# A change to a kernel

A Trainium2 kernel in raw Bass. Each change is traced through the code before it is run; then its result is given, and at the end why.

## The inputs

From the reference program:

~~~python
D_MODEL = 1024
BATCH = 1
SEQ = 512
DEPTH = 2
GRID_W = 64
CHUNK = 128
EPS = 1e-6
MIX_WIDTH = D_MODEL
RET_HEADS = 8
RET_DH = (MIX_WIDTH // 2) // RET_HEADS
RET_WIDTH = RET_HEADS * RET_DH
ROPE_BASE = 10000.0
NA_HEADS = 8
NA_DH = (MIX_WIDTH // 2) // NA_HEADS
NA_WIDTH = NA_HEADS * NA_DH
NA_WIN_R = 8
NA_WIN_C = 16
NA_QBLK = 16
AB_IN_DIM = 4 * RET_WIDTH + 3 * NA_WIDTH
SSD_INNER = 2 * D_MODEL
SSD_HEADDIM = 64
SSD_HEADS = SSD_INNER // SSD_HEADDIM
SSD_GROUPS = 4
SSD_HPG = SSD_HEADS // SSD_GROUPS
SSD_STATE = 128
SSD_CONV = 5
SSD_XBC = SSD_INNER + 2 * SSD_GROUPS * SSD_STATE
SSD_IN_DIM = SSD_INNER + SSD_XBC + 2 * SSD_HEADS
FFN_DIM = 2816
FFN_CONV = 3
N_EVEN = (DEPTH + 1) // 2
N_ODD = DEPTH // 2
CHUNK_2 = 64
N_MIXERS = 4
N_A = len(range(0, DEPTH, N_MIXERS))
N_B = len(range(1, DEPTH, N_MIXERS))
N_C = len(range(2, DEPTH, N_MIXERS))
N_D = len(range(3, DEPTH, N_MIXERS))
Q_BLOCK = 128
MLA_HEADS = 16
MLA_NOPE = 64
MLA_ROPE = 32
MLA_V = 64
def setup_inputs(seed=0):
    out = dict(first_inputs(seed))
    for name, value in second_inputs(seed + 1).items():
        if name != "x":
            out[name + "_2"] = value
    return out
def setup_inputs(seed=0):
    import zlib
    import numpy as np
    out = dict(_drawn_inputs(seed))
    spreads = {}
    factors = {'c_conv_b': 2.952,
     'norm_mix_2': 6.07,
     'norm_ffn_2': 3.682,
     'mla_q_norm_2': 8.0,
     'mla_kv_norm_2': 8.0,
     'mla_q_gain_2': 8.0,
     'mla_k_gain_2': 8.0,
     'mlstm_head_norm_2': 8.0}
    for name, (base, spread) in spreads.items():
        noise = np.random.default_rng([zlib.crc32(name.encode()), seed]).standard_normal(out[name].shape)
        drawn = base * np.exp(spread * noise) if base else spread * noise
        out[name] = __import__('jax').numpy.asarray(drawn.astype(out[name].dtype))
    for name, factor in factors.items():
        out[name] = (out[name] * factor).astype(out[name].dtype)
    return out
~~~

## The kernel

This version passes the check below. Parts that the changes do not touch are left out, as marked.

~~~python
import math
from contextlib import ExitStack
import numpy as np
import concourse.bass as bass
from concourse import mybir
F32 = mybir.dt.float32
F32R = mybir.dt.float32r
ALU = mybir.AluOpType
ACT = mybir.ActivationFunctionType
AX = mybir.AxisListType
P = 128
SEQ = 512
DM = 1024
KT = DM // P
NT = SEQ // P
EPS = 1e-6
HD = 64
BLOCK = 8 * P
RET_HEADS = 8
NA_HEADS = 8
GRID_W = 64
ROWS = SEQ // GRID_W
WIN_R, WIN_C, QBLK = 8, 16, 16
# ... lines 24 to 26 left out
MLA_HEADS, MLA_QK, MLA_NOPE, MLA_ROPE = 16, 96, 64, 32
# ... lines 28 to 37 left out
NEG = -1e30
# ... lines 39 to 42 left out
FIRST = {}
_at = 0
for _name, _n in STREAM:
    FIRST[_name] = _at
# ... lines 47 to 58 left out
TABLES = {"base": [("ident", P), ("ones", P)],
# ... lines 60 to 62 left out
TABLE_WORDS = {k: sum(n for _, n in v) for k, v in TABLES.items()}
RPB_READ = 48 * 15
# ... lines 65 to 97 left out
class At:
    def __init__(self, base, r=None, step=4):
        self.base, self.r, self.step = base, r, step
    def __add__(self, k):
        return At(self.base + k, self.r, self.step)
    def half(self):
        return At(self.base // 2, self.r, self.step // 2)
    def quarter(self):
        return At(self.base // 4, self.r, self.step // 4)
    def value(self, mult=1, plus=0):
        b = self.base * mult + plus
        return b if self.r is None else self.r * (self.step * mult) + b
def tiles(eng, lo, hi, group=4):
# ... lines 111 to 118 left out
def build(nc, A, stop=None):
    with ExitStack() as ctx:
        sems = {}
        def sem(name):
            if name not in sems:
                sems[name] = ctx.enter_context(nc.semaphore(name))
            return sems[name]
# ... lines 126 to 128 left out
        def place(name, n, dt=F32, at=None):
            if at is None:
                at = top[0]
                top[0] += (n + 7) // 8 * 8
            assert at + n <= words, (name, at, n, words)
            return nc.alloc_sbuf_tensor_at(name, [P, n], dt, offset=base_byte + 4 * at), at
        xT, _ = place("xT", KT * SEQ)
        wraw, w_at = place("wraw", 4 * BLOCK)
        wlo, _ = place("wlo", 4 * BLOCK, F32R, at=w_at)
        whi, _ = place("whi", 4 * BLOCK, F32R)
        hnhi, hn_at = place("hnhi", KT * SEQ, F32R)
        hnlo, _ = place("hnlo", KT * SEQ, F32R)
        ahi, a_at = place("ahi", 2 * SEQ, F32R)
        alo, _ = place("alo", 2 * SEQ, F32R)
        mT, m_at = place("mT", KT * SEQ)
# ... lines 144 to 150 stand in the diff
        over_hn, _ = place("over_hn", 2 * KT * SEQ, at=hn_at)
# ... lines 152 to 157 stand in the diff
        ident, ones = base_t[:, 0:P], base_t[:, P:2 * P]
        bank = [ctx.enter_context(nc.psum_tensor(f"bank{i}", [P, SEQ], F32)) for i in range(8)]
        def tile(m, lo=0, hi=P):
            if isinstance(m, At):
                if m.r is None:
# ... lines 163 to 166 left out
        def col(name, i=0, lo=0, hi=P):
            if isinstance(i, At):
                if i.r is not None:
                    return cols[lo:hi, bass.ds(i.value(1, COL[name]), 1)]
                i = i.base
            return cols[lo:hi, COL[name] + i:COL[name] + i + 1]
        def xt(m):
            return xT[:, m * SEQ:(m + 1) * SEQ]
        def mt(m):
            return mT[:, m * SEQ:(m + 1) * SEQ]
# ... lines 177 to 194 left out
        def ordered(name):
            steps = [0]
            def step(eng, instruction):
                steps[0] += 1
                instruction.then_inc(sem(name), 1)
                eng.wait_ge(sem(name), steps[0])
            return step
        act_order, dve_order = ordered("act_order"), ordered("dve_order")
        def extra(b):
            return 5 * PAIRS * sum(b >= FIRST[f"mlp_down{f}"] for f in range(2))
# ... lines 205 to 209 left out
        def sp_stream(sp):
            sp_load(sp, At(2))
            sp_load(sp, At(3))
            rows, query = FIRST["c_in"] + 17, FIRST["mla_q"]
            for i in map(At, range(4, 32)):
                sp.wait_ge(sem("w_used"), i.value(1, -3))
# ... lines 216 to 230 left out
                    sp.wait_ge(sem("w_used"), i.value(1, -3))
# ... lines 232 to 240 left out
                    sp.wait_ge(sem("w_used"), i.value(1, extra(rest) - 3))
# ... lines 242 to 258 left out
        def sp_mla_rotary(sp, i):
# ... lines 260 to 268 left out
            half = MLA_ROPE // 2
# ... lines 270 to 278 left out
        def act_split(act, i):
            if i.base >= NBLOCKS:
                return
            slot = i.base % 4
            act.wait_ge(sem(f"w_loaded{slot}"), i.quarter().value(16, 16))
            act.activation(whi[:, slot * BLOCK:(slot + 1) * BLOCK], wraw[:, slot * BLOCK:(slot + 1) * BLOCK],
                           ACT.Copy).then_inc(sem("w_hi"), 1)
        def act_split_quarter(act, i, q):
            at = i % 4 * BLOCK + q * 2 * P
            act.wait_ge(sem(f"w_loaded{i % 4}"), i // 4 * 16 + 16)
            ins = act.activation(whi[:, at:at + 2 * P], wraw[:, at:at + 2 * P], ACT.Copy)
            if q == 3:
                ins.then_inc(sem("w_hi"), 1)
        def dve_split_quarter(dve, i, q):
            at = i % 4 * BLOCK + q * 2 * P
            dve.wait_ge(sem("w_hi"), i + 1)
            ins = dve.tensor_tensor(wlo[:, at:at + 2 * P], wraw[:, at:at + 2 * P], whi[:, at:at + 2 * P], ALU.subtract)
            if q == 3:
                ins.then_inc(sem("w_lo"), 1)
        def dve_split(dve, i):
            if i.base >= NBLOCKS:
                return
            slot = i.base % 4
            dve.wait_ge(sem("w_hi"), i.value(1, 1 + extra(i.base)))
            dve.tensor_tensor(low_home(i), wraw[:, slot * BLOCK:(slot + 1) * BLOCK],
                              whi[:, slot * BLOCK:(slot + 1) * BLOCK], ALU.subtract).then_inc(sem("w_lo"), 1)
        def dve_split_half(dve, i, part):
            at = i.base % 4 * BLOCK + part * (BLOCK // 2)
            dve.wait_ge(sem("w_hi"), i.base + 1)
            ins = dve.tensor_tensor(wlo[:, at:at + BLOCK // 2], wraw[:, at:at + BLOCK // 2], whi[:, at:at + BLOCK // 2],
                                    ALU.subtract)
            if part:
                ins.then_inc(sem("w_lo"), 1)
        def low_home(i):
# ... lines 313 to 316 left out
            at = i.base % 4 * BLOCK
            return wlo[:, at:at + BLOCK]
        def w_parts(i, c, n=P):
            at = (i.base % 4) * BLOCK + c
            return whi[:, at:at + n], low_home(i)[:, c:c + n]
        def three(pe, out, w, a, start, stop):
            (wh, wl), (ah, al) = w, a
            pe.matmul(out, wh, ah, start=start, stop=False)
            pe.matmul(out, wh, al, start=False, stop=False)
            return pe.matmul(out, wl, ah, start=False, stop=stop)
        def hn_parts(k):
            return hnhi[:, k * SEQ:(k + 1) * SEQ], hnlo[:, k * SEQ:(k + 1) * SEQ]
        def act_exp_ln(act):
            act.preload_act_table_set("natural_log_exp_and_others")
        UP_OF = ["ab_in", "up0", "c_in", "up1", "mla_d", "mlp_up0", "ml_in", "mlp_up1"]
# ... lines 332 to 337 stand in the diff
        X_PIECES = (0, 2, 4)
        def act_norm(act, n):
            g, g0 = NORM_G[n]
            for m in range(KT):
                if n == 0:
                    if m == 0:
                        act.wait_ge(sem("moved0"), 32)
# ... lines 345 to 362 stand in the diff
                    act_split(act, At(FIRST[UP_OF[n]] + 2))
        def act_square(act, m):
# ... lines 365 to 371 stand in the diff
            for m in range(lo, hi):
                dve.wait_ge(sem("norm_sq"), 8 * n + m + 1)
                ins = dve.tensor_tensor(mt(0), mt(0), mt(m), ALU.add)
                if m < KT - 1:
                    dve_order(dve, ins)
                else:
                    ins.then_inc(sem("norm_added"), 1)
        def pe_norm_sum(pe, n):
            if n == 0:
                pe.wait_ge(sem("base_loaded"), 32)
            pe.wait_ge(sem("norm_added"), n + 1)
            pe.matmul(bank[4][:, :], ones, mt(0), start=True, stop=True).then_inc(sem("norm_sum"), 1)
# ... lines 384 to 422 left out
        def dve_scaled(dve, name, m, norm, out, done, scale=None, view=None, hi=P):
            wait_up(dve, name, m)
            if m.base == 0:
                dve.wait_ge(sem("norm_rstd"), norm + 1)
            src, by = bank[m.base % 4][0:hi, :], rstd[0:hi, :]
            if view:
                src, by = src.rearrange(view, r=ROWS), by.rearrange(view, r=ROWS)
            if scale is None:
                dve.tensor_tensor(out, src, by, ALU.mult).then_inc(sem(done), 1)
            else:
                dve.scalar_tensor_tensor(out=out, in0=src, scalar=scale, in1=by, op0=ALU.mult, op1=ALU.mult)\
                    .then_inc(sem(done), 1)
# ... lines 435 to 441 stand in the diff
            for lo, hi, read, more in segments:
                if more == TOKENS:
                    pe_tokens(pe, name, lo, read)
                    continue
                for m in tiles(pe, max(lo, first), hi):
                    i = m + b0
                    pe.wait_ge(sem("w_lo"), i.value(1, 1 + extra(b0)))
                    if read:
# ... lines 450 to 456 stand in the diff
                        between(pe, m.base)
        def pe_up_first(pe, b0, norm, lags):
            def weights(b):
                pe.wait_ge(sem("w_lo"), b0 + b + 1 + extra(b0))
            for s in range(KT + max(lags[-1], 1)):
                for b, lag in enumerate(lags):
                    if lag:
                        continue
                    if s < KT:
# ... lines 466 to 472 stand in the diff
                for b, lag in enumerate(lags):
                    k = s - max(lag, 1)
# ... lines 475 to 492 stand in the diff
                b = FIRST[name] + lo + i
                pe.wait_ge(sem("w_lo"), b + 1 + extra(FIRST[name]))
                for t in range(NT):
                    if i == 0:
                        pe.wait_ge(sem(read), lo - 3 + t)
                    for x in range(2):
                        k = 2 * i + x
                        a = [part[:, t * P:(t + 1) * P] for part in hn_parts(k)]
# ... lines 501 to 503 left out
                mm.then_inc(sem("w_used"), 1)
# ... lines 505 to 520 left out
        def wait_up(eng, name, m):
            eng.wait_ge(sem("w_used"), m.value(1, FIRST[name] + 1 + extra(FIRST[name])))
        def act_high(act, name, k):
            src, ready, _ = MIXERS[name]
            ready(act, k)
            if k.base >= 2:
                act.wait_ge(sem("w_used"), k.value(1, FIRST[name] - 1 + extra(FIRST[name])))
            c = (k.base % 2) * SEQ
            act.activation(ahi[:, c:c + SEQ], src(k), ACT.Copy).then_inc(sem("a_hi"), 1)
        def dve_low_part(dve, name, k):
            dve.wait_ge(sem("a_hi"), k.value(1, A0[name] + 1))
            c = (k.base % 2) * SEQ
            dve.tensor_tensor(alo[:, c:c + SEQ], MIXERS[name][0](k), ahi[:, c:c + SEQ], ALU.subtract).then_inc(sem("a_lo"), 1)
        def split_at(name, K, k):
            return k.r is not None or {"c_out": 2, "ml_out": 1}.get(name, 0) <= k.base < K - 1
        def act_down(act, name, K, begun):
            b0 = FIRST[name]
# ... lines 538 to 543 left out
        def dve_down(dve, name, K, begun):
            b0 = FIRST[name]
            for lo, hi in ((0, 4), (4, K - 2), (K - 2, K)):
                for k in tiles(dve, lo, hi):
# ... lines 548 to 551 left out
                    if split_at(name, K, k):
                        dve_split(dve, k + (b0 + 2))
                    if name == "ml_out" and k.r is None and k.base in (1, 3):
                        dve_ml_gate(dve, 2 + k.base // 3)
        def pe_down(pe, name, K, d, free):
            b0 = FIRST[name]
            order = BANKS_FREED.get(name, (4, 5, 6, 7, 0, 1, 2, 3))
            def part(k, m):
# ... lines 560 to 566 stand in the diff
                    pe.wait_ge(sem("w_lo"), k.value(1, b0 + 1 + extra(b0)))
                    for m in order if lo == 0 else range(KT):
                        if lo == 0:
# ... lines 570 to 590 stand in the diff
                    pe_ssd_total(pe, 3)
                if name == "ml_out" and (k, lo) == (1, 0):
                    pe_ml_total(pe, 3)
                pe_row(pe, name, k, lo, hi)
        def pe_row(pe, name, k, lo, hi):
            if lo == 0:
                pe.wait_ge(sem("a_lo"), A0[name] + k + 1)
                pe.wait_ge(sem("w_lo"), FIRST[name] + k + 1 + extra(FIRST[name]))
            for m in BANKS_FREED[name][lo:hi]:
                if k == 0:
                    MIXERS[name][2](pe, m)
                mm = pe_product(pe, name, At(k), m)
            if hi == KT:
                mm.then_inc(sem("w_used"), 1)
        def pe_product(pe, name, k, m):
            c = (k.base % 2) * SEQ
            return three(pe, bank[m][:, :], w_parts(k + FIRST[name], m * P), (ahi[:, c:c + SEQ], alo[:, c:c + SEQ]),
# ... lines 608 to 685 stand in the diff
                    wait_down(dve, name, K, d, m)
                    dve.tensor_tensor(xt(m), xt(m), bank[m][:, :], ALU.add).then_inc(sem("x_ready"), 1)
                if m >= 1 and d < 7:
                    dve_low(dve, d + 1, m - 1)
                if m == 3:
                    dve_split(dve, At(FIRST[name] + K + 1))
        D_OF = {"ab_out": (0, 8), "down0": (1, 22), "c_out": (2, 16), "down1": (3, 22),
                "mla_o": (4, 8), "mlp_down0": (5, 32), "ml_out": (6, 8), "mlp_down1": (7, 32)}
        A0 = {}
        taken = 0
        for name_, (_, k_) in D_OF.items():
# ... lines 697 to 704 left out
        def act_ffn_up(act, f):
            b0 = FIRST[f"up{f}"]
            for lo, hi in ((0, 4), (4, 40), (40, 44)):
                for m in tiles(act, lo, hi):
# ... lines 709 to 714 left out
                    if m.base >= 4:
                        act.wait_ge(sem("ffn_hidden"), m.half().value(1, 22 * f - 1))
                    act.activation(cbuf(m), ubuf(m), ACT.Identity, bias=col("fb", m + 44 * f),
                                   scale=col("fw", m + (132 * f + 44))).then_inc(sem("ffn_center"), 1)
# ... lines 719 to 721 left out
        def dve_ffn_up(dve, f):
            b0 = FIRST[f"up{f}"]
            for lo, hi in ((0, 4), (4, 40), (40, 44)):
                for m in tiles(dve, lo, hi):
# ... lines 726 to 738 left out
                    dve.scalar_tensor_tensor(out=c[:, 1:SEQ], in0=u[:, 0:SEQ - 1], scalar=col("fw", m + 132 * f),
                                             in1=c[:, 1:SEQ], op0=ALU.mult, op1=ALU.add).then_inc(sem("ffn_left"), 1)
# ... lines 741 to 778 left out
        def summed(f, what, n=None):
# ... lines 780 to 787 left out
        HALF_N = SEQ // 2
# ... lines 789 to 818 left out
                sp.wait_ge(sem("w_lo"), i - 3 + extra(i))
# ... lines 820 to 822 left out
                sp.wait_ge(sem("w_lo"), max(split(f, q, n) for q in ("a11", "a12", "a22")))
# ... lines 824 to 831 left out
            pool.wait_ge(sem("w_used"), used(f, "a11", PAIRS - 1))
# ... lines 833 to 847 left out
            def high(q, n):
                if n == 0 or (q, n) == ("a22", 1):
                    act.wait_ge(sem("w_used"), plain_used(f, {"a11": 4, "s1": 4, "a12": 5, "s2": 5, "s3": 2, "s4": 2, "a22": 3}[q]))
                else:
                    act.wait_ge(sem("w_used"), used(f, q, n - 2 if q == "a22" else n - 1))
                if q in SUM_AT:
                    act.wait_ge(sem("sum_dve"), summed(f, q, n))
                    src = sum_raw(q)
                else:
                    wait_block(act, f, n, q == "a22")
                    src = block_raw(f, n, q)
                act.activation(quarter_hi(f, q, n), src, ACT.Copy).then_inc(sem("w_hi"), 1)
            def copy_z(n):
                act.wait_ge(sem("w_used"), used(f, "a11", n))
# ... lines 862 to 870 left out
                act.wait_ge(sem("w_used"), used(f, "s4", n))
                act.activation(pair_tile(n, 0, 1), pair_bank(n, "w"), ACT.Relu).then_inc(sem("mlp_relu"), 1)
            def relu_x(n):
                act.wait_ge(sem("w_used"), used(f, "a12", n))
                act.activation(pair_tile(n, 0, 0), pair_bank(n, "x"), ACT.Relu)
            def relu_z(n):
                act.wait_ge(sem("w_used"), used(f, "a22", n))
                act.activation(pair_tile(n, 1, 0), pair_bank(n, "z"), ACT.Relu).then_inc(sem("mlp_relu"), 1)
            def copy_w(n):
                act.wait_ge(sem("w_used"), used(f, "s1", n))
# ... lines 881 to 934 left out
            act.wait_ge(sem("w_lo"), split(f, "s4", PAIRS - 1))
            act_high(act, f"mlp_down{f}", At(0))
            act_high(act, f"mlp_down{f}", At(1))
            act.wait_ge(sem("w_used"), used(f, "s2", PAIRS - 1))
# ... lines 939 to 944 left out
            act.wait_ge(sem("w_used"), used(f, "a22", PAIRS - 1))
# ... lines 946 to 977 left out
                    dve.wait_ge(sem("w_lo"), split(f, q, n - 1))
# ... lines 979 to 983 left out
            def low(q, n):
                dve.wait_ge(sem("w_hi"), split(f, q, n))
                src = sum_raw(q) if q in SUM_AT else block_raw(f, n, q)
                dve.tensor_tensor(quarter_low(q, n), src, quarter_hi(f, q, n), ALU.subtract).then_inc(sem("w_lo"), 1)
            def sum_w(n):
                dve.wait_ge(sem("w_used"), used(f, "s2", n))
# ... lines 990 to 992 left out
                dve.wait_ge(sem("w_used"), used(f, "s3", n))
# ... lines 994 to 1054 left out
                pe.wait_ge(sem("w_lo"), split(f, q, n))
# ... lines 1056 to 1072 left out
                mm.then_inc(sem("w_used"), 1)
# ... lines 1074 to 1140 left out
        def pe_softmax(pe, n0, items, soft, turned, turn_banks, first, before, hook, begun, part=None, turn_ahead=False):
# ... lines 1142 to 1198 left out
                                       scale=items[n]["scale"][e], accum_out=stat(1, n, e)).then_inc(sem("item_exp"), 1)
                hook(act, n)
        def dve_softmax(dve, n0, items, soft, ready, hook, part=None):
# ... lines 1202 to 1342 left out
        def rows(h):
            return (h % 2) * HD, (h % 2) * HD + HD
# ... lines 1345 to 1385 left out
            dve.wait_ge(sem("base_loaded"), 32)
# ... lines 1387 to 1401 left out
                act.wait_ge(sem("w_used"), FIRST["ab_in"] + 28)
# ... lines 1403 to 1509 left out
            pool.wait_ge(sem("w_used"), FIRST["ab_in"] + 28)
# ... lines 1511 to 1528 left out
            def between(pe, m):
                if m == 4:
                    pe_columns(pe, 0, bank[5])
# ... lines 1532 to 1551 left out
            def ready(dve, n):
                dve.wait_ge(sem("na_table"), 6 * (n // 4) + 6)
                if n == 1:
                    dve.wait_ge(sem("ret_valued"), 15)
# ... lines 1556 to 1631 left out
            def between(pe, m):
                pe_dt(pe, {6: 0, 8: 1, 12: 2}.get(m))
                if m >= 21:
                    pe_turn(pe, 0, m - 21)
# ... lines 1636 to 1704 left out
            dve.wait_ge(sem("w_used"), Z0 + j + 1)
# ... lines 1706 to 1787 left out
            def added(j):
                pool.wait_ge(sem("group_sq"), j + 1)
                if j % 4 >= 2:
                    pool.wait_ge(sem("squares_added"), j // 4 * 3 + j % 4 - 1)
                if j % 4:
                    pool.tensor_tensor(ssd_squares(1), ssd_squares(1), ssd_squares(0), ALU.add).then_inc(sem("squares_added"), 1)
# ... lines 1794 to 1846 left out
                    pe.wait_ge(sem("w_lo"), Z0 + j + 1)
# ... lines 1848 to 1852 left out
                    mm.then_inc(sem("w_used"), 1)
# ... lines 1854 to 1880 left out
            def square(j):
                act.wait_ge(sem("ssd_gated"), j + 1)
                if j % 4 == 1:
                    act.wait_ge(sem("group_sum"), j // 4)
                elif j:
                    act.wait_ge(sem("squares_added"), j // 4 * 3 + max(j % 4 - 1, 0))
                act.activation(ssd_squares(j), tile(XC + j), ACT.Square).then_inc(sem("group_sq"), 1)
# ... lines 1888 to 2017 left out
        RMS = [(0, 3, "qn", Q_RANK), (3, 5, "kvn", KV_RANK)]
# ... lines 2019 to 2070 left out
                dve.wait_ge(sem("w_used"), FIRST["mla_d"] + 6)
# ... lines 2072 to 2096 left out
            def between(pe, m):
                if m == 3:
                    pe_latent_sums(pe, 0)
# ... lines 2100 to 2112 left out
                eng.wait_ge(sem("w_used"), PROJ[i][0] + 1)
# ... lines 2114 to 2128 left out
                pe.wait_ge(sem("w_lo"), b + 1)
# ... lines 2130 to 2142 left out
                mm.then_inc(sem("w_used" if LAST[i] else "proj_done"), 1)
# ... lines 2144 to 2280 left out
        MLA_ITEMS = [mla_item(n) for n in range(32)]
# ... lines 2282 to 2371 left out
                                   scale=MLA_ITEMS[m]["scale"][e], accum_out=mla_stat(1, m, e)).then_inc(sem("item_exp"), 1)
# ... lines 2373 to 2477 left out
            def between(pe, m):
                pe_ml_gates(pe, {5: 0, 6: 1, 8: 2}.get(m))
                if m == 4:
                    pe_columns(pe, 6, bank[7][:, 256:260])
# ... lines 2482 to 2610 left out
                    pe.wait_ge(sem("w_lo"), i + 1 + extra(i))
# ... lines 2612 to 2615 left out
                    mm.then_inc(sem("w_used"), 1)
# ... lines 2617 to 2657 left out
            def root(h):
                act.wait_ge(sem("group_sum"), h + 1 + 4)
                act_rsqrt(act, ml_bank(h, 2)[:, :], ml_r(h), 1.0 / 256, EPS, "group_rstd")
# ... lines 2661 to 2762 left out
        def ml_ready(eng, k):
            eng.wait_ge(sem("ml_out"), k.value(1, 1))
# ... lines 2765 to 2777 left out
        def hidden(kind, base):
            def ready(eng, k):
                eng.wait_ge(sem(kind), k.value(1, base + 1))
# ... lines 2781 to 2791 left out
        MIXERS = {"ab_out": (ab_src, ab_ready, ab_free), "c_out": (ssd_src, ssd_ready, ssd_free),
# ... lines 2793 to 2799 left out
        POST = {0: ("mix_post", 0), 1: ("ffn_post", 0), 2: ("mix_post", 8), 3: ("ffn_post", 8)}
# ... lines 2801 to 2805 left out
            return 2
        def act_out(act, name):
            d, K = D_OF[name]
# ... lines 2809 to 2815 stand in the diff
            dve_down(dve, name, K, begun(name))
            if d < 4:
                dve_post(dve, name, K, d, *POST[d])
            else:
                dve_add(dve, name, K, d)
        def pe_out(pe, name):
            d, K = D_OF[name]
            pe_down(pe, name, K, d, MIXERS[name][2])
        block = ctx.enter_context(nc.Block())
        @block.sync
        def _(sp):
# ... lines 2827 to 2833 left out
            load_x(1)
            load_x(2)
            sp.dma_start(base_t[:, :], A["t_base"]).then_inc(sem("base_loaded"), 16)
# ... lines 2837 to 2843 stand in the diff
        def _(pool):
            for v, c in CONSTS.items():
                pool.memset(stats[:, c:c + 1], v).then_inc(sem("consts"), 1)
            pool.memset(sq[:, 0:3 * P], 0.0).then_inc(sem("consts"), 1)
            pool.wait_ge(sem("norm_sum"), 1)
            pool.dma_start(arena[:, AB_T["blk64"]:AB_T["blk64"] + TABLE_WORDS["ab"]], A["t_ab"])\
                .then_inc(sem("tables_loaded"), 16)
# ... lines 2851 to 2864 stand in the diff
            pool_pairs(pool, 0)
            pool.wait_ge(sem("w_used"), used(0, "a22", PAIRS - 1))
            pool.dma_start(arena[:, ML_T["stepF"]:ML_T["stepF"] + TABLE_WORDS["step"]], A["t_step"])\
# ... lines 2868 to 2871 left out
        def _(act):
            act.dma_start(cols[:, 0:KT], A["cols"][:, 0:KT]).then_inc(sem("moved0"), 16)
            act_exp_ln(act)
            act.wait_ge(sem("consts"), 3)
# ... lines 2876 to 2881 stand in the diff
            act_exp_ln(act)
            act_out(act, "down0")
# ... lines 2884 to 2900 left out
        def _(dve):
# ... lines 2902 to 2928 left out
        def _(pe):
# ... lines 2930 to 3029 left out
    rows = [rpb.reshape(NA_HEADS, -1)[:, s:s + RPB_READ] for s in (15 * (15 - c) + 7 - r for c in range(QBLK) for r in range(ROWS))]
# ... lines 3031 to 3046 left out
~~~

## The check

Each version is built for the chip and then run in the instruction-level simulator with its race detector on. The run must end, and the outputs must be finite and agree with the reference within bounds. A version can fail by a data race, a semaphore race, a deadlock, NaN or inf, wrong values, a read of memory that it has not written, or a refusal by the build. The simulator fills memory that was never written with NaN and refuses most reads of bytes that still belong to an earlier tile.

## Change 1, to the kernel above

~~~diff
--- before.py
+++ after.py
@@ -144,7 +144,7 @@
         rstd, _ = place("rstd", SEQ)
         sq, sq_at = place("sq", 2 * SEQ)
         cols, _ = place("cols", NCOLS)
-        base_t, _ = place("base_t", TABLE_WORDS["base"])
+        base_t, base_at = place("base_t", TABLE_WORDS["base"])
         stats, _ = place("stats", 32)
         arena_n = words - top[0]
         arena, arena_at = place("arena", arena_n)
@@ -152,6 +152,7 @@
         cq_parts, _ = place("cq_parts", 6 * SEQ, F32R, at=m_at)
         over_a, _ = place("over_a", 4 * SEQ, at=a_at)
         quarter_lo, _ = place("quarter_lo", 7 * QUARTER, F32R, at=arena_at + MLP_TILES * SEQ + 4 * 2 * QUARTER)
+        round_ones, _ = place("round_ones", P, F32R, at=base_at + P)
         odd_lo, _ = place("odd_lo", QUARTER, F32R, at=sq_at + QUARTER)
         tok_hi, _ = place("tok_hi", 4 * 2 * QUARTER, F32R, at=arena_at + MLP_TILES * SEQ)
         tok_lo, _ = place("tok_lo", 4 * 2 * QUARTER, F32R, at=m_at)
@@ -332,6 +333,7 @@
         NORM_G = [("mix_pre", 0), ("ffn_pre", 0), ("mix_pre", 8), ("ffn_pre", 8),
                   ("mix2", 0), ("ffn2", 0), ("mix2", 8), ("ffn2", 8)]
         POSTED = (1, 2, 3, 4)
+        ROWS_BEFORE = (0, 8, 24, 40, 56, 72, 80, 88)
         def act_rsqrt(act, src, dst, scale, eps, done, lo=0, hi=P, power=-0.5):
             act_order(act, act.activation(dst, src, ACT.Ln, bias=const(eps, lo, hi), scale=scale))
             act.activation(dst, dst, ACT.Exp, scale=power).then_inc(sem(done), 1)
@@ -345,18 +347,8 @@
                     elif m in X_PIECES:
                         act.wait_ge(sem(f"moved{X_PIECES.index(m)}"), 16)
                 else:
-                    if n in POSTED and m == 0:
-                        act.wait_ge(sem("post_unit"), 10 * n - 8)
-                        act.activation(hn_parts(0)[0][:, 0:HALF], xt(0)[:, 0:HALF], ACT.Copy, scale=col(g, g0))
-                    act.wait_ge(sem("x_ready"), 8 * (n - 1) + m + 1)
-                if n in POSTED and m == 0:
-                    act.activation(hn_parts(0)[0][:, HALF:SEQ], xt(0)[:, HALF:SEQ], ACT.Copy, scale=col(g, g0))\
-                        .then_inc(sem("norm_hi"), 1)
-                    act_square(act, 0)
-                    continue
+                    act.wait_ge(sem("x_ready"), 8 * (n - 5) + m + 1)
                 act.activation(hn_parts(m)[0], xt(m), ACT.Copy, scale=col(g, g0 + m)).then_inc(sem("norm_hi"), 1)
-                if n in POSTED:
-                    act_square(act, m)
                 if n == 0 and m == 1 or n > 4 and m == 2:
                     act_split(act, At(FIRST[UP_OF[n]] + 1))
                 if m == 5 and n > 4:
@@ -365,7 +357,7 @@
             act.activation(mt(m), xt(m), ACT.Square).then_inc(sem("norm_sq"), 1)
         def dve_low(dve, n, m):
             g, g0 = NORM_G[n]
-            dve.wait_ge(sem("norm_hi"), 8 * n + m + 1)
+            dve.wait_ge(sem("norm_hi"), ROWS_BEFORE[n] + m + 1)
             dve.scalar_tensor_tensor(out=hn_parts(m)[1], in0=xt(m), scalar=col(g, g0 + m), in1=hn_parts(m)[0],
                                      op0=ALU.mult, op1=ALU.subtract).then_inc(sem("hn_ready"), 1)
         def dve_norm_sum(dve, n, lo, hi):
@@ -435,7 +427,10 @@
         def pe_up(pe, name, norm, segments, between=None):
             b0 = FIRST[name]
             first = 3 if norm in POSTED else 2
-            pe_up_first(pe, b0, norm, (0, 0, 1) if norm in POSTED else (0, 3) if norm else (0, 2))
+            if norm in POSTED:
+                pe_up_halves(pe, b0, norm)
+            else:
+                pe_up_first(pe, b0, norm, (0, 3) if norm else (0, 2))
             if between:
                 for m in range(first):
                     between(pe, m)
@@ -450,7 +445,7 @@
                         pe.wait_ge(sem(read), m.value(1, more))
                     for k in range(KT):
                         mm = three(pe, bank[m.base % 4][:, :], w_parts(i, k * P), hn_parts(k), k == 0, k == KT - 1)
-                        if m.r is None and m.base == first and k == (1 if norm in POSTED else 3):
+                        if m.r is None and m.base == first and k == (4 if norm in POSTED else 3):
                             pe_norm_sum(pe, norm)
                     mm.then_inc(sem("w_used"), 1)
                     if between and m.r is None:
@@ -466,7 +461,7 @@
                         if s == 0:
                             weights(b)
                         if b == 0:
-                            pe.wait_ge(sem("norm_hi"), 8 * norm + s + 1)
+                            pe.wait_ge(sem("norm_hi"), ROWS_BEFORE[norm] + s + 1)
                         (wh, wl), high = w_parts(At(b0 + b), s * P), hn_parts(s)[0]
                         pe.matmul(bank[b][:, :], wh, high, start=s == 0, stop=False)
                         pe.matmul(bank[b][:, :], wl, high, start=False, stop=False)
@@ -475,18 +470,54 @@
                     if not 0 <= k < KT:
                         continue
                     if b == 0:
-                        pe.wait_ge(sem("hn_ready"), 8 * norm + k + 1)
+                        pe.wait_ge(sem("hn_ready"), ROWS_BEFORE[norm] + k + 1)
                     if lag:
                         if k == 0:
                             weights(b)
-                            if norm in POSTED:
-                                pe.wait_ge(sem("post_unit"), 10 * norm - 7 + b)
                         mm = three(pe, bank[b][:, :], w_parts(At(b0 + b), k * P), hn_parts(k), k == 0, k == KT - 1)
                     else:
                         mm = pe.matmul(bank[b][:, :], w_parts(At(b0 + b), k * P)[0], hn_parts(k)[1], start=False,
                                        stop=k == KT - 1)
                     if k == KT - 1:
                         mm.then_inc(sem("w_used"), 1)
+        LAG = 4
+        def pe_up_halves(pe, b0, norm):
+            d = norm - 1
+            def term(b, k, c, w, a, stop=False):
+                return pe.matmul(bank[b][:, c:c + HALF], w_parts(At(b0 + b), k * P)[w], hn_parts(k)[a][:, c:c + HALF],
+                                 start=k == 0 and w == 0 and a == 0, stop=stop)
+            def begin(b, i):
+                if i == 0:
+                    pe.wait_ge(sem("w_lo"), b0 + b + 1 + extra(b0))
+                pe.wait_ge(sem("post_unit"), 16 * d + 8 * i + b + 1)
+            for i, c in enumerate(HALVES):
+                for s in range(KT + LAG):
+                    if s < KT:
+                        pe.wait_ge(sem("norm_hi"), ROWS_BEFORE[norm] + 8 * i + s + 1)
+                        for b in range(2):
+                            if s == 0:
+                                begin(b, i)
+                            term(b, s, c, 0, 0)
+                            term(b, s, c, 1, 0)
+                    k = s - 1
+                    if 0 <= k < KT:
+                        pe.wait_ge(sem("hn_ready"), ROWS_BEFORE[norm] + 8 * i + k + 1)
+                        for b in range(2):
+                            mm = term(b, k, c, 0, 1, k == KT - 1)
+                            if i and k == KT - 1:
+                                mm.then_inc(sem("w_used"), 1)
+                    k = s - LAG
+                    if k >= 0:
+                        if k == 0:
+                            begin(2, i)
+                        if i == 0 and k == SUM_AT_ROW:
+                            pe_post_sum(pe, d, 1)
+                        term(2, k, c, 0, 0)
+                        term(2, k, c, 0, 1)
+                        mm = term(2, k, c, 1, 0, k == KT - 1)
+                if i:
+                    mm.then_inc(sem("w_used"), 1)
+        SUM_AT_ROW = 5
         TOKENS = "tokens"
         def pe_tokens(pe, name, lo, read):
             for i in range(4):
@@ -560,7 +591,7 @@
                 return pe_product(pe, name, k, m)
             if name in FIRST_ROWS:
                 pe_down_first(pe, name)
-            last = K - 1 if d < 4 else K - 2
+            last = K - 2
             for lo, hi in ((2, last),) if name in FIRST_ROWS else ((0, 1), (1, last)):
                 for k in tiles(pe, lo, hi):
                     pe.wait_ge(sem("a_lo"), k.value(1, A0[name] + 1))
@@ -570,21 +601,48 @@
                             free(pe, m)
                         mm = part(k, m)
                     mm.then_inc(sem("w_used"), 1)
-            skew = K - 1 - last
-            for s in range(KT + 2 * skew):
-                if s in (0, 2 * skew):
+            if d < 4:
+                pe_down_halves(pe, name, K, d)
+                return
+            for s in range(KT + 2):
+                if s in (0, 2):
                     k = last + (s > 0)
                     pe.wait_ge(sem("a_lo"), A0[name] + k + 1)
                     pe.wait_ge(sem("w_lo"), b0 + k + 1 + extra(b0))
-                if skew and s < KT:
+                if s < KT:
                     mm = part(At(K - 2), s)
                     if s == KT - 1:
                         mm.then_inc(sem("w_used"), 1)
-                if s >= 2 * skew:
-                    m = s - 2 * skew
+                if s >= 2:
+                    m = s - 2
                     part(At(K - 1), m).then_inc(sem("down_done" if m < KT - 1 else "w_used"), 1)
-            if d < 4:
-                pe_post(pe, d)
+        def pe_down_halves(pe, name, K, d):
+            b0 = FIRST[name]
+            def ready(k):
+                pe.wait_ge(sem("a_lo"), A0[name] + k + 1)
+                pe.wait_ge(sem("w_lo"), b0 + k + 1 + extra(b0))
+            def half(k, m, c, stop=False):
+                a = k % 2 * SEQ + c
+                out, (wh, wl) = bank[m][:, c:c + HALF], w_parts(At(b0 + k), m * P)
+                pe.matmul(out, wh, ahi[:, a:a + HALF], start=False, stop=False, skip_group_check=bool(c))
+                pe.matmul(out, wh, alo[:, a:a + HALF], start=False, stop=False, skip_group_check=bool(c))
+                return pe.matmul(out, wl, ahi[:, a:a + HALF], start=False, stop=stop, skip_group_check=bool(c))
+            ready(K - 2)
+            for m in range(KT):
+                if m < 4:
+                    pe_product(pe, name, At(K - 2), m)
+                else:
+                    half(K - 2, m, 0)
+            ready(K - 1)
+            for m in range(KT):
+                half(K - 1, m, 0, True).then_inc(sem("down_done"), 1)
+            for m in range(4, KT):
+                mm = half(K - 2, m, HALF)
+            mm.then_inc(sem("w_used"), 1)
+            for m in range(KT):
+                if m == 3:
+                    pe_post_sum(pe, d, 0)
+                half(K - 1, m, HALF, True).then_inc(sem("down_done" if m < KT - 1 else "w_used"), 1)
         def pe_down_first(pe, name):
             for k, lo, hi in FIRST_ROWS[name]:
                 if name == "c_out" and (k, lo) == (1, 2):
@@ -608,78 +666,152 @@
                          k.r is None and k.base == 0, k.r is None and k.base == D_OF[name][1] - 1)
         def wait_down(eng, name, K, d, m):
             if m < KT - 1:
-                eng.wait_ge(sem("down_done"), 7 * d + m + 1)
+                eng.wait_ge(sem("down_done"), 60 + 7 * (d - 4) + m + 1)
             else:
                 eng.wait_ge(sem("w_used"), FIRST[name] + K + extra(FIRST[name]))
         HALF = SEQ // 2
         HALVES = (0, HALF)
-        def post_squares(c):
-            return bank[c // HALF][:, c:c + HALF]
-        def post_sq(m):
-            return over_hn[:, m * SEQ:(m + 1) * SEQ]
+        SUM_BANKS = (0, 3)
+        def post_sum(i):
+            return bank[SUM_BANKS[i]][:, 0:HALF]
+        def post_sq(m, c):
+            return over_hn[:, m * SEQ + c:m * SEQ + c + HALF]
+        def post_parts(c):
+            return hn_parts(7)[1][:, c:c + HALF], hn_parts(6)[1][:, c:c + HALF]
+        X_BY_DVE = (0, 1, 4)
+        def x_added(d, i, m):
+            if m in X_BY_DVE:
+                return sem("x_dve"), len(X_BY_DVE) * (2 * d + i) + X_BY_DVE.index(m) + 1
+            return sem("x_pool"), (KT - len(X_BY_DVE)) * (2 * d + i) + m - sum(j < m for j in X_BY_DVE) + 1
+        def wait_half(eng, name, K, d, i, m):
+            if i and m == KT - 1:
+                eng.wait_ge(sem("w_used"), FIRST[name] + K + extra(FIRST[name]))
+            else:
+                eng.wait_ge(sem("down_done"), 15 * d + 8 * i + m + 1)
+        SQUARES = [(0, m) for m in range(KT)] + [(1, 0), (0, "sum"), (1, 1), (1, 2)] + [(1, m) for m in range(3, KT)] + [(1, "sum")]
+        def squared(d, i, m):
+            return len(SQUARES) * d + SQUARES.index((i, m)) + 1
+        ADDED = {"scaled": 1, ("sum", 0): 2, ("low", 0): 3, ("sum", 1): 4, ("low", 1): 5}
+        def added(d, what):
+            return len(ADDED) * d + ADDED[what]
         def act_post(act, name, K, d):
-            act_split(act, At(FIRST[name] + K + 1))
+            g, g0 = NORM_G[d + 1]
+            nxt = FIRST[name] + K
+            def square(i, m):
+                c = HALVES[i]
+                wait_half(act, name, K, d, i, m)
+                act.activation(post_sq(m, c), bank[m][:, c:c + HALF], ACT.Square).then_inc(sem("post_sq"), 1)
+            def sum_high(i):
+                act.wait_ge(sem("post_added"), added(d, ("sum", i)))
+                act.activation(post_parts(HALVES[i])[0], post_sq(0, HALVES[i]), ACT.Copy).then_inc(sem("post_sq"), 1)
+            def root(i):
+                act.wait_ge(sem("post_sum"), 2 * d + i + 1)
+                act_rsqrt(act, post_sum(i), rstd[:, HALVES[i]:HALVES[i] + HALF], 1.0 / DM, EPS, "post_rstd")
+            def high(i, m):
+                c = HALVES[i]
+                act.wait_ge(*x_added(d, i, m))
+                act.activation(hn_parts(m)[0][:, c:c + HALF], xt(m)[:, c:c + HALF], ACT.Copy, scale=col(g, g0 + m))\
+                    .then_inc(sem("norm_hi"), 1)
+            act_split(act, At(nxt + 1))
             for m in range(KT):
-                wait_down(act, name, K, d, m)
-                act.activation(post_sq(m), bank[m][:, :], ACT.Square).then_inc(sem("post_sq"), 1)
-            act_split(act, At(FIRST[name] + K + 2))
-            for c in HALVES:
-                act.wait_ge(sem("post_sum"), 2 * d + (1 if c == 0 else 2))
-                act_rsqrt(act, post_squares(c), rstd[:, c:c + HALF], 1.0 / DM, EPS, "post_rstd")
-        def pe_post(pe, d):
-            for c in HALVES:
-                pe.wait_ge(sem("post_scaled"), 2 * d + (2 if c else 1))
-                for m in (KT - 2, 0, KT - 1):
-                    if m == 0:
-                        pe.wait_ge(sem("post_added"), d + 1)
-                    else:
-                        pe.wait_ge(sem("post_sq"), 8 * d + m + 1)
-                    mm = pe.matmul(post_squares(c), ones, post_sq(m)[:, c:c + HALF], start=m == KT - 2, stop=m == KT - 1)
-                mm.then_inc(sem("post_sum"), 1)
-            pe.wait_ge(sem("post_rstd"), 2 * d + 1)
-            pe_busy(pe, bank[0], 5)
-        def pe_busy(pe, out, n):
-            for _ in range(n):
-                pe.matmul(out[:, 0:2 * P], ones, base_t[:, 0:2 * P], start=True, stop=True)
+                square(0, m)
+            square(1, 0)
+            sum_high(0)
+            square(1, 1)
+            square(1, 2)
+            root(0)
+            for m in range(3, KT):
+                square(1, m)
+                if m == 5:
+                    high(0, 0)
+                if m == 6:
+                    high(0, 1)
+            act_split(act, At(nxt + 2))
+            for m in range(2, KT):
+                high(0, m)
+            sum_high(1)
+            root(1)
+            for m in range(KT):
+                high(1, m)
+                act_square(act, m)
+        def pe_post_sum(pe, d, i):
+            pe.wait_ge(sem("post_added"), added(d, ("low", i)))
+            if i:
+                pe.wait_ge(sem("post_unit"), 16 * d + SUM_BANKS[1] + 1)
+            high, low = post_parts(HALVES[i])
+            pe.matmul(post_sum(i), round_ones[:, :], high, start=True, stop=False)
+            pe.matmul(post_sum(i), round_ones[:, :], low, start=False, stop=True).then_inc(sem("post_sum"), 1)
         def dve_post(dve, name, K, d, g, g0):
-            dve_split(dve, At(FIRST[name] + K + 1))
-            dve.wait_ge(sem("post_sq"), 8 * d + 1)
-            dve.tensor_scalar(mt(0), bank[0][:, :], col(g, g0), None, ALU.mult).then_inc(sem("post_scaled"), 1)
-            dve.wait_ge(sem("post_scaled"), 2 * d + 1)
-            for m in range(1, KT - 2):
-                dve.wait_ge(sem("post_sq"), 8 * d + m + 1)
-                ins = dve.tensor_tensor(post_sq(0), post_sq(0), post_sq(m), ALU.add)
-                if m < KT - 3:
+            n = d + 1
+            ng, ng0 = NORM_G[n]
+            def add(i, m):
+                c = HALVES[i]
+                dve.wait_ge(sem("post_sq"), squared(d, i, m))
+                ins = dve.tensor_tensor(post_sq(0, c), post_sq(0, c), post_sq(m, c), ALU.add)
+                if m < KT - 1:
                     dve_order(dve, ins)
                 else:
                     ins.then_inc(sem("post_added"), 1)
-            dve.tensor_scalar(mt(1), bank[1][:, :], col(g, g0 + 1), None, ALU.mult).then_inc(sem("post_scaled"), 1)
-            dve_split_half(dve, At(FIRST[name] + K + 2), 0)
+            def sum_low(i):
+                high, low = post_parts(HALVES[i])
+                dve.wait_ge(sem("post_sq"), squared(d, i, "sum"))
+                dve.tensor_tensor(low, post_sq(0, HALVES[i]), high, ALU.subtract).then_inc(sem("post_added"), 1)
+            def unit(i, m):
+                c = HALVES[i]
+                y, by = mt(m)[:, c:c + HALF], rstd[:, c:c + HALF]
+                if m == 0:
+                    dve.wait_ge(sem("post_rstd"), 2 * d + i + 1)
+                if m == 0 and i == 0:
+                    dve.wait_ge(sem("post_added"), added(d, "scaled"))
+                    dve.tensor_tensor(y, y, by, ALU.mult).then_inc(sem("post_unit"), 1)
+                else:
+                    dve.scalar_tensor_tensor(out=y, in0=bank[m][:, c:c + HALF], scalar=col(g, g0 + m), in1=by,
+                                             op0=ALU.mult, op1=ALU.mult).then_inc(sem("post_unit"), 1)
+            def x_add(i, m):
+                c = HALVES[i]
+                dve.wait_ge(sem("post_unit"), 16 * d + 8 * i + m + 1)
+                dve.tensor_tensor(xt(m)[:, c:c + HALF], xt(m)[:, c:c + HALF], mt(m)[:, c:c + HALF], ALU.add)\
+                    .then_inc(x_added(d, i, m)[0], 1)
+            def low(i, m):
+                c = HALVES[i]
+                dve.wait_ge(sem("norm_hi"), ROWS_BEFORE[n] + 8 * i + m + 1)
+                dve.scalar_tensor_tensor(out=hn_parts(m)[1][:, c:c + HALF], in0=xt(m)[:, c:c + HALF], scalar=col(ng, ng0 + m),
+                                         in1=hn_parts(m)[0][:, c:c + HALF], op0=ALU.mult, op1=ALU.subtract)\
+                    .then_inc(sem("hn_ready"), 1)
+            def rows(i, lag, after):
+                for m in range(KT + lag):
+                    if m < KT:
+                        unit(i, m)
+                        if m in X_BY_DVE:
+                            x_add(i, m)
+                    if m >= lag:
+                        low(i, m - lag)
+                    after(m)
+            def between(m):
+                if m == 3:
+                    dve_split(dve, At(FIRST[name] + K + 2))
+                if m >= 7:
+                    add(1, m - 4)
+            dve_split(dve, At(FIRST[name] + K + 1))
+            wait_half(dve, name, K, d, 0, 0)
+            dve.tensor_scalar(mt(0)[:, 0:HALF], bank[0][:, 0:HALF], col(g, g0), None, ALU.mult).then_inc(sem("post_added"), 1)
+            for m in range(1, KT):
+                add(0, m)
+            sum_low(0)
+            add(1, 1)
+            add(1, 2)
+            rows(0, 2, between)
+            add(1, 6)
+            add(1, 7)
+            sum_low(1)
+            rows(1, 2, lambda m: None)
+        def pool_post(pool, d):
             for i, c in enumerate(HALVES):
-                dve.wait_ge(sem("post_rstd"), 2 * d + i + 1)
-                y, x = mt(0)[:, c:c + HALF], xt(0)[:, c:c + HALF]
-                dve.tensor_tensor(y, y, rstd[:, c:c + HALF], ALU.mult).then_inc(sem("post_unit"), 1)
-                dve.wait_ge(sem("post_unit"), 10 * d + 2 * i + 1)
-                dve.tensor_tensor(x, x, y, ALU.add).then_inc(sem("x_ready" if i else "post_unit"), 1)
-                if i == 0:
-                    dve_split_half(dve, At(FIRST[name] + K + 2), 1)
-            dve.wait_ge(sem("post_scaled"), 2 * d + 2)
-            dve.tensor_tensor(mt(1), mt(1), rstd[:, :], ALU.mult).then_inc(sem("post_unit"), 1)
-            dve.wait_ge(sem("post_unit"), 10 * d + 4)
-            dve.tensor_tensor(xt(1), xt(1), mt(1), ALU.add).then_inc(sem("x_ready"), 1)
-            for m in range(2, KT + 2):
-                if m == 3:
-                    dve.wait_ge(sem("post_unit"), 10 * d + 5)
-                    dve.tensor_tensor(xt(2), xt(2), mt(2), ALU.add).then_inc(sem("x_ready"), 1)
-                if m < KT:
-                    dve.scalar_tensor_tensor(out=mt(m), in0=bank[m][:, :], scalar=col(g, g0 + m), in1=rstd[:, :],
-                                             op0=ALU.mult, op1=ALU.mult).then_inc(sem("post_unit"), 1)
-                dve_low(dve, d + 1, m - 2)
-        def pool_post(pool, d):
-            pool.wait_ge(sem("x_ready"), 8 * d + 3)
-            for m in range(3, KT):
-                pool.wait_ge(sem("post_unit"), 10 * d + m + 3)
-                pool.tensor_tensor(xt(m), xt(m), mt(m), ALU.add).then_inc(sem("x_ready"), 1)
+                for m in range(KT):
+                    if m not in X_BY_DVE:
+                        pool.wait_ge(sem("post_unit"), 16 * d + 8 * i + m + 1)
+                        pool.tensor_tensor(xt(m)[:, c:c + HALF], xt(m)[:, c:c + HALF], mt(m)[:, c:c + HALF], ALU.add)\
+                            .then_inc(x_added(d, i, m)[0], 1)
         def dve_add(dve, name, K, d):
             for m in range(KT + 1):
                 if m < KT:
@@ -2809,7 +2941,7 @@
             act_down(act, name, K, begun(name))
             if d < 4:
                 act_post(act, name, K, d)
-            if d < 7:
+            elif d < 7:
                 act_norm(act, d + 1)
         def dve_out(dve, name):
             d, K = D_OF[name]
@@ -2837,7 +2969,7 @@
             sp.dma_start(cols[:, KT:NCOLS], A["cols"][:, KT:NCOLS]).then_inc(sem("base_loaded"), 16)
             sp_stream(sp)
             for m in range(KT):
-                sp.wait_ge(sem("x_ready"), 56 + m + 1)
+                sp.wait_ge(sem("x_ready"), 24 + m + 1)
                 sp.dma_start(A["out"][m * P:(m + 1) * P, :], xt(m)).then_inc(sem("out_stored"), 16)
             sp.wait_ge(sem("out_stored"), 16 * KT)
         @block.gpsimd
@@ -2851,14 +2983,12 @@
             pool.dma_start(arena[:, NA_BIAS:NA_BIAS + NA_HEADS * RPB_READ], A["rpb"]).then_inc(sem("side_loaded"), 16)
             pool_na_tables(pool)
             pool_post(pool, 0)
-            pool.wait_ge(sem("x_ready"), 8)
             pool.dma_start(arena[:, SSD_T["stepF"]:SSD_T["stepF"] + TABLE_WORDS["step"]], A["t_step"])\
                 .then_inc(sem("tables_loaded"), 16)
             pool_post(pool, 1)
             pool_decays(pool)
             pool_post(pool, 2)
             pool_post(pool, 3)
-            pool.wait_ge(sem("x_ready"), 24)
             pool.dma_start(arena[:, MLA_T["mmask"]:MLA_T["mmask"] + TABLE_WORDS["mla"]], A["t_mla"])\
                 .then_inc(sem("tables_loaded"), 16)
             pool_mla(pool)
@@ -2876,6 +3006,8 @@
             act_split(act, At(0))
             act_norm(act, 0)
             act_ab_up(act)
+            act.wait_ge(sem("base_loaded"), 32)
+            act.activation(round_ones[:, :], ones, ACT.Copy)
             act_ab(act)
             act_out(act, "ab_out")
             act_ffn_up(act, 0)
~~~

### Trace

**Step 1. Hunks in order.**
- `base_at` is kept and `round_ones` (F32R, P words) is placed over `ones`.
- `ROWS_BEFORE` gives bases for `norm_hi` and `hn_ready`.
- `act_norm` loses its POSTED branches and waits `x_ready` at `8*(n-5)+m+1`.
- `dve_low` and `pe_up_first` take the new bases.
- `pe_up` calls `pe_up_halves` on banks 0 to 2, and the norm sum moves to k == 4.
- `pe_down` ends in `pe_down_halves`, which works on half banks.
- `act_post`, `dve_post` and `pool_post` are rewritten by halves, with `x_dve`, `x_pool`, `post_added` and `SUM_BANKS = (0, 3)`.
- SP's output waits become `24 + m + 1`, two Pool `x_ready` waits go, and ACT writes `round_ones` after `act_ab_up`.

**Step 2. Counts of rows.** Norm 0 gives 8 `norm_hi`, and norms 1 to 4 give 16 each: bases 0, 8, 24, 40, 56, then 72, 80, 88. The tuple agrees. `x_ready` now comes only from `dve_add`, d = 4..7: n = 5 waits 1..8 and the output waits 25..32. `down_done` gives 8 + 7 = 15 per d below 4, so 60 before d = 4, and then 7 each. All match. Other users of `x_ready` in left-out lines cannot be judged.

**Step 3. Down tail, K = 8, d = 0.** `last` is 6. Rows 1..5 run whole. Row 6 is whole for banks 0..3 and columns 0:256 for banks 4..7. Row 7 does columns 0:256 of all banks, then row 6 does the upper halves of 4..7, then row 7 the upper halves. Every (k, m, half) appears once. No `start=True` occurs here before a bank is complete, so the bits stay set. `w_used` rises for row 6 before row 7, in order. The load of block nxt+2 needs `w_used` nxt-1, which row 6 supplies before `act_split(nxt+2)` is needed.

**Step 4. Sum in bank 0.** `pe_post_sum(pe, d, 0)` runs at m == 3, after `half(K-1, 0, HALF)`. Its start clears the bits of all bank 0, but both halves there are finished and data stays. It waits `post_added` 5d+3. DVE reaches 3 after scaled, sum and low, and low waits `post_sq` 10, which follows `square(1, 0)` at 9. So ACT's read of bank 0's upper half and DVE's scaled read are both over. Could PE wait for itself? `square(1, 0)` needs `down_done` 9, issued at m == 0. `square(1, 1)` comes after `sum_high(0)`. No cycle.

**Step 5. ACT and DVE counts.** `SQUARES` has 8, then (1,0) = 9, (0,sum) = 10, (1,1) = 11, (1,2) = 12, (1,3..7) = 13..17, (1,sum) = 18; ACT issues exactly that. DVE adds for half 1 are 1 and 2 before `rows`, then 3, 4, 5 at m = 7, 8, 9, then 6 and 7. At m = 2, `low(0, 0)` waits a `norm_hi` that ACT issues after `square(1, 5)`. That needs `x_dve` 1, already given. At m = 3, `low(0, 1)` needs `high(0, 1)`, again with its x row added, and the split of nxt+2 follows ACT's. `low(0, 2)` needs Pool's row 2, released by `post_unit` 3. Row 7 of half 0 needs `x_pool` 5: 7 - 3 + 1 = 5. The waits progress.

**Step 6. Aliases in hn.** `post_sq(m, c)` lies on `hnhi` row m. `high(0, 0)` overwrites the half-0 total. It waits for `x_dve`, behind unit, `post_rstd`, the PE sum and `sum_low(0)`, so both readers are done. `post_parts` uses `hnlo` rows 7 and 6 at the same half. `low(0, 7)` writes row 7 columns 0:256 after PE's read, and `sum_high(1)` writes columns 256:512 only. The half-1 pair is overwritten by `low(1, 6)` and `low(1, 7)` after `post_rstd` 2d+2. `act_square` writes `mt(m)` after `x_added(d, 1, m)`, so the last adder has read it. No stale or early byte is found.

**Step 7. Up halves.** For i = 0, bank b waits `post_unit` 16d+b+1. The start clears bits in a bank whose upper half is finished down data still to be read; only bits go. At s = 9, k is 5 and the half-1 sum is issued into bank 3 after `post_unit` 16d+4 and `post_added` 5d+5. DVE reaches 5 without needing later PE work. For i = 1, waits are 16d+9.., so `unit(1, b)` has read the upper half before the overwrite. `w_used` comes at s = 8 for b = 0, 1 and at the end for b = 2: once each, in order. Tile 3 reuses bank 3 after `hn_ready` of half 1 row 7, behind `unit(1, 3)` and `root(1)`.

**Step 8. Bank sharing.** Can two engines meet in one bank? ACT's `square(0, 0)` and DVE's scaled read both wait only for `down_done` 15d+1, and both read bank 0. PE writes bank 4's upper half while nothing orders ACT's `square(0, 4)` on the lower half. The Trainium skill's PSUM page says such pairs in one bank and quadrant collide on hardware, reads with reads included. In bytes these are disjoint or read-only, so an overlap-based detector has no conflicting access. Whether this simulator judges by bank is not shown. This stays open and is the largest risk.

**Step 9. `round_ones`.** ACT waits `base_loaded` 32, both DMAs, so `ones` is written. It rewrites the same bytes with 1.0 as F32R, giving the sum matmuls matching F32R operands on both sides. PE reads it only after `post_added`, behind later ACT increments, and the Trainium skill calls ACT's queue strict FIFO. Earlier PE reads of `ones` for norm 0 precede `norm_sum`; the ACT wait on it, and any other `ones` reads during `act_ab`, would be in left-out lines.

**Step 10. Removed Pool waits.** `pool_post(0)` ends on `post_unit` 16, after every bank of the down product was read, so the arena sources are consumed before the table DMA. `pool_post(3)` ends on 64 likewise. Operands are SBUF only, legal for Pool. `pe_busy` and `post_scaled` vanish together with their printed uses.

**Step 11. Weighing.** The counts, bits and aliases all close. The riskiest new access is the start in bank 0 for the half-0 sum, closed by `pe.wait_ge(sem("post_added"), added(d, ("low", i)))`. What remains is the bank-level meeting of step 8, which would make a conflict if the detector counts whole banks, and the unseen readers of `ones`. The forecast is a pass, with a race as the main alternative.

Verdict before the run: it passes the check (chance of passing: 64 in 100).

### Result

The version failed with a data race.

~~~text
PsumBankConflict: PSUM bank conflict (core 0): DVE READ(bank0) and the earlier Activation READ(bank0) both use PSUM bank 0, partitions 0-31, and nothing orders them: the earlier instruction is Activation instruction #170 and engine DVE is only synchronized with Activation instructions through #169.
Prior Instruction I-1728 : ACT Activation wait:S[down_done]>=1 out=[dt.float32@over_hn_64_set:[[8192, 128], [1, 256]]] in=[dt.float32@bank0_set:[[512, 128], [1, 256]], 0, 1, 0] func=ActivationFunctionType.Square  update:S[post_sq]++1
Current Instruction I-6352 : DVE TensorScalarPtr wait:S[down_done]>=1 out=[dt.float32@mT_57_set:[[4096, 128], [1, 256]]] in=[dt.float32@bank0_set:[[512, 128], [1, 256]], dt.float32@cols_60_set+16:[[666, 128], [1, 1]]] op0=AluOpType.mult reverse0=False op1=AluOpType.bypass reverse1=False apply_transpose=False is_tensor_scalar_addr=False is_scalar_tensor_tensor=False is_tensor_tensor_scan=False negate_second_output=False  update:S[post_added]++1
~~~

## Trying a fix

Step 8 found it: I-1728 is `square(0, 0)`, I-6352 `dve_post`'s scaled read, both on `down_done` 1. A repair must order each bank's users; here it puts PE's upper-half writes behind lower-half readers, and `unit(1, 2)` behind bank 2's lower writes, the latter by issuing the half-1 sum last.

~~~diff
--- before.py
+++ after.py
@@ -511,6 +511,4 @@
                         if k == 0:
                             begin(2, i)
-                        if i == 0 and k == SUM_AT_ROW:
-                            pe_post_sum(pe, d, 1)
                         term(2, k, c, 0, 0)
                         term(2, k, c, 0, 1)
@@ -518,5 +516,6 @@
                 if i:
                     mm.then_inc(sem("w_used"), 1)
-        SUM_AT_ROW = 5
+                else:
+                    pe_post_sum(pe, d, 1)
         TOKENS = "tokens"
         def pe_tokens(pe, name, lo, read):
@@ -637,5 +636,7 @@
             for m in range(KT):
                 half(K - 1, m, 0, True).then_inc(sem("down_done"), 1)
+            pe.wait_ge(sem("post_added"), added(d, "scaled"))
             for m in range(4, KT):
+                pe.wait_ge(sem("post_sq"), squared(d, 0, m))
                 mm = half(K - 2, m, HALF)
             mm.then_inc(sem("w_used"), 1)
@@ -794,5 +795,5 @@
                     add(1, m - 4)
             dve_split(dve, At(FIRST[name] + K + 1))
-            wait_half(dve, name, K, d, 0, 0)
+            dve.wait_ge(sem("post_sq"), squared(d, 0, 0))
             dve.tensor_scalar(mt(0)[:, 0:HALF], bank[0][:, 0:HALF], col(g, g0), None, ALU.mult).then_inc(sem("post_added"), 1)
             for m in range(1, KT):
~~~

`post_sq` orders the two bank 0 reads. PE's new waits need only lower-half squares and the scaled read, so no cycle arises, and no count changes. The moved sum makes `post_rstd` 2d+2 follow every lower-half write of bank 2. Later unit reads already follow ACT's squares through `norm_hi` and `w_hi`. Left-out readers of `ones` and `hnlo` remain the main risk, along with the group checks on half banks. Chance of passing: 68 in 100.

The patched version read memory that it had not written, or went out of bounds.

~~~text
RuntimeError: Attempt to read data for sbuf tensor base_t_61 (id: 18) accessed memory that's potentially conflicting with
  - round_ones_68 (line 134, 
~~~

### A second try, on top of the first

The bank conflict no longer shows; another fault that it hid does. The message, cut after `line 134`, says a read through `base_t` met bytes that belong to `round_ones`. The change placed `round_ones` at `base_at + P`, the bytes of `ones`, and ACT's Copy after `act_ab_up` hands them over. `pe_norm_sum` still reads `ones` for every later norm, and left-out readers likely do too. The refused reader is not named. A repair can put F32R ones in other bytes. The arena takes all remaining words, so a new place would shrink it. `hnlo` row 5, columns 256 to 383, suits: `low(0, 5)` stops at column 255, and `low(1, 5)` runs behind `post_rstd` 2d+2, after both sums. ACT writes them in `sum_high(0)`, whose later `post_sq` increment reaches PE through `post_added`.

~~~diff
--- before.py
+++ after.py
@@ -145,5 +145,5 @@
         sq, sq_at = place("sq", 2 * SEQ)
         cols, _ = place("cols", NCOLS)
-        base_t, base_at = place("base_t", TABLE_WORDS["base"])
+        base_t, _ = place("base_t", TABLE_WORDS["base"])
         stats, _ = place("stats", 32)
         arena_n = words - top[0]
@@ -153,5 +153,4 @@
         over_a, _ = place("over_a", 4 * SEQ, at=a_at)
         quarter_lo, _ = place("quarter_lo", 7 * QUARTER, F32R, at=arena_at + MLP_TILES * SEQ + 4 * 2 * QUARTER)
-        round_ones, _ = place("round_ones", P, F32R, at=base_at + P)
         odd_lo, _ = place("odd_lo", QUARTER, F32R, at=sq_at + QUARTER)
         tok_hi, _ = place("tok_hi", 4 * 2 * QUARTER, F32R, at=arena_at + MLP_TILES * SEQ)
@@ -680,4 +679,6 @@
         def post_parts(c):
             return hn_parts(7)[1][:, c:c + HALF], hn_parts(6)[1][:, c:c + HALF]
+        def round_ones():
+            return hn_parts(5)[1][:, HALF:HALF + P]
         X_BY_DVE = (0, 1, 4)
         def x_added(d, i, m):
@@ -705,4 +706,6 @@
             def sum_high(i):
                 act.wait_ge(sem("post_added"), added(d, ("sum", i)))
+                if i == 0:
+                    act.activation(round_ones(), ones, ACT.Copy)
                 act.activation(post_parts(HALVES[i])[0], post_sq(0, HALVES[i]), ACT.Copy).then_inc(sem("post_sq"), 1)
             def root(i):
@@ -741,6 +744,6 @@
                 pe.wait_ge(sem("post_unit"), 16 * d + SUM_BANKS[1] + 1)
             high, low = post_parts(HALVES[i])
-            pe.matmul(post_sum(i), round_ones[:, :], high, start=True, stop=False)
-            pe.matmul(post_sum(i), round_ones[:, :], low, start=False, stop=True).then_inc(sem("post_sum"), 1)
+            pe.matmul(post_sum(i), round_ones(), high, start=True, stop=False)
+            pe.matmul(post_sum(i), round_ones(), low, start=False, stop=True).then_inc(sem("post_sum"), 1)
         def dve_post(dve, name, K, d, g, g0):
             n = d + 1
@@ -3009,5 +3012,4 @@
             act_ab_up(act)
             act.wait_ge(sem("base_loaded"), 32)
-            act.activation(round_ones[:, :], ones, ACT.Copy)
             act_ab(act)
             act_out(act, "ab_out")
~~~

`base_t` keeps its bytes, so reads of `ones` meet no other tensor. The rewritten ones sit in `hnlo` itself, between its last readers and `low(1, 5)`, and no semaphore count changes. ACT keeps its `base_loaded` wait. The new risk is a left-out user of the same `hnlo` bytes, though the sum parts already write rows 6 and 7 there at that stage. A further hidden bank conflict or an accuracy miss remains possible. Chance of passing: 72 in 100.

The patched version passed the check.

The pass confirms that the kernel runs without the two faults shown; it was not run on a chip. The patch cures both. It gives up issuing the half-1 sum ahead of bank 2's rows 5 to 7, and its `post_added` wait stands before bank 4's upper half although bank 0 is written only later. The PE waits and the moved sum were not tested alone. That left-out code reads `ones` was a guess.

## Why change 1 failed

The check judges PSUM by bank and partitions, as its message says, so two reads of the same bytes by different engines need an order too. Before the change, `dve.wait_ge(sem("post_sq"), 8 * d + 1)` put the scaled read behind ACT's square. The change waited on the shared producer instead.

A chip could be harmed. The Trainium skill's page on PSUM says a ScalarE read with a VectorE read on one bank and quadrant at the same time raises `PSUM_COLLISION`, and colliding reads mostly return wrong data.

The second fault follows the simulator's rule that bytes belong to the tile that took them last. Rewriting the same values through a second name is enough to have most reads through the first refused, until a new write through the first. Before the change those bytes had one name. The message shows no wrong value: by its name the table holds ones, and the copy writes them back, so moving the copy answers the simulator's rule and not a harm shown for a chip.

The trace in hindsight. Step 8 found the pair, then reasoned that "an overlap-based detector has no conflicting access" and left open whether the simulator judges by bank. Step 11 forecast a pass, with a race as the main alternative.

Step 4 ordered only the sum at m == 3. `half(K - 1, 0, HALF)` at m == 0 already writes bank 0 with nothing ordering it after DVE's scaled read.

Step 7's "only bits go" holds, but the step looked at bytes alone. After the half-1 sum at s = 9, PE still writes bank 2 columns 0:256 for rows 5 to 7, while `unit(1, 2)` may read its upper half. Banks 0 and 1 are finished at s = 8. The runs reported neither meeting; the patched version orders both.

`unit(0, 3)` against `square(1, 3)` was already ordered, because `low(0, 0)` before it waits for a `norm_hi` that ACT issues after `square(1, 5)`.

Step 9 asked when `ones` is read, but not under which name. It saw that the copy "rewrites the same bytes with 1.0", and left the other readers to left-out lines. The printed `pe_norm_sum` reads `ones` through `base_t` for every later norm. Step 11's "The counts, bits and aliases all close" is therefore false for the alias of `round_ones` and `ones`.

To carry over. When whole-bank PSUM work is split into column halves, or a wait on one reader is replaced by a wait on the shared producer, list every pair of engines touching each bank and demand an order between them. Disjoint columns and read against read do not excuse a pair in the same quadrant. When a tile is laid over another, list the reads through the old name that follow a write through the new one with no new write through the old name between them, even if the values stay equal.
